# A change to a kernel

A Trainium2 kernel in raw Bass. Each change is traced through the code before it is run; then its result is given, and at the end why.

## The inputs

From the reference program:

~~~python
D_MODEL = 1024
BATCH = 1
SEQ = 512
DEPTH = 1
CHUNK = 64
ROPE_THETA = 10000.0
RMS_EPS = 1e-6
NEG_INF = -1e30
A_HEADS = 8
A_HEAD_DIM = 64
A_WIDTH = A_HEADS * A_HEAD_DIM
IDX_HEADS = 8
IDX_DIM = 64
IDX_ROPE_DIM = 32
TOPK_MAX = 256
SPARSE_Q_BLOCK = 32
B_HEADS = 8
B_NOPE_DIM = 64
B_ROPE_DIM = 32
B_QK_DIM = B_NOPE_DIM + B_ROPE_DIM
B_V_DIM = 64
B_WIDTH = B_HEADS * B_V_DIM
Q_LORA = 384
KV_LORA = 256
DENSE_Q_BLOCK = 128
D_MIX = A_WIDTH + B_WIDTH
IN_SPLITS = (A_WIDTH, A_WIDTH, A_WIDTH, A_WIDTH, IDX_HEADS * IDX_DIM, IDX_DIM, IDX_HEADS,
             Q_LORA, KV_LORA, B_ROPE_DIM, B_WIDTH)
D_IN = 4 * A_WIDTH + IDX_HEADS * IDX_DIM + IDX_DIM + IDX_HEADS + Q_LORA + KV_LORA + B_ROPE_DIM + B_WIDTH
DEPTH_2 = 4
N_MIXERS = 3
BLOCK = 128
N_BUCKETS = 32
MAX_DISTANCE = 128
N_BIAS_CH = 16
DA_HEADS = 8
DA_QK_DIM = 64
DA_V_DIM = 2 * DA_QK_DIM
SB_HEADS = 16
SB_DIM = D_MODEL // SB_HEADS
SW_Q_HEADS = 16
SW_KV_HEADS = 4
SW_DIM = 64
SW_WINDOW = 128
D_FF = 2752
def setup_inputs(seed=0):
    out = dict(first_inputs(seed))
    for name, value in second_inputs(seed + 1).items():
        if name != "x":
            out[name + "_2"] = value
    return out
def setup_inputs(seed=0):
    import zlib
    import numpy as np
    out = dict(_drawn_inputs(seed))
    spreads = {}
    factors = {'norm_gain': 3.956,
     'a_q_norm': 8.0,
     'a_k_norm': 8.0,
     'b_q_latent_norm': 8.0,
     'b_kv_latent_norm': 8.0,
     'b_q_norm': 8.0,
     'b_k_norm': 8.0,
     'sw_sinks_2': 64.0,
     'rel_bias_2': 2.798,
     'attn_norm_2': 8.0,
     'ffn_norm_2': 8.0,
     'da_lambda_2': 8.0,
     'da_subln_2': 8.0,
     'sw_w_qkv_2': 5.435,
     'ffn_conv_b_2': 8.0}
    for name, (base, spread) in spreads.items():
        noise = np.random.default_rng([zlib.crc32(name.encode()), seed]).standard_normal(out[name].shape)
        drawn = base * np.exp(spread * noise) if base else spread * noise
        out[name] = __import__('jax').numpy.asarray(drawn.astype(out[name].dtype))
    for name, factor in factors.items():
        out[name] = (out[name] * factor).astype(out[name].dtype)
    return out
~~~

## The kernel

This version passes the check below. Parts that the changes do not touch are left out, as marked.

~~~python
from contextlib import ExitStack
from itertools import chain as joined
import math
import numpy as np
import concourse.bass as bass
from concourse import mybir
F32 = mybir.dt.float32
F32R = mybir.dt.float32r
ALU = mybir.AluOpType
ACT = mybir.ActivationFunctionType
AX = mybir.AxisListType
P = 128
S = 512
# ... lines 14 to 33 left out
N_CH = 16
SLOTS = 3
LAST_DOWN = f"down{N_LAYERS - 1}"
TOKENS = (slice(0, S // 2), slice(S // 2, S))
RESULT = (slice(0, 4), slice(4, 6), slice(6, 8))
TOEP = 640
# ... lines 40 to 49 left out
MIXER = ("diff", "stick", "window", "diff")
# ... lines 51 to 71 left out
    def at(self, name, k):
        return self.base.get(name, 0) + k
# ... lines 74 to 78 left out
PAIRS_B = B_HEADS // 2
# ... lines 80 to 99 left out
TURNS_AFTER = (1, 0, 0, 0, 0, 0, 0, 0)
PAIRS_AFTER = (0, 1, 2, 2, 2, 2, 2, 1)
def some_after(table, unit, first=0):
    done = first + sum(table[:unit])
    return range(done, done + table[unit])
ROOTS = {"q_latent": (0, 0, TT), "q_b": (1, 0, 32), "kv_latent": (2, 32, TT), "k_b": (3, 32, 32),
         "k_a": (4, 0, 32), "q_a": (5, 32, 32)}
TILES = KT
QK_V = ("qk", "qk", "v") * 4
# ... lines 109 to 115 stand in the diff
WINDOW_V_UNIT = 5
HI_AT = {"diff": {3: (0, 1), 4: (1, 0), 5: (1, 2), 6: (2, 1), 7: (3, 0), 8: (3, 2), 9: (4, 1), 10: (5, 0),
                  11: (5, 2), 12: (6, 1), 13: (7, 0), 14: (8, 0)}}
HI_AT["stick"] = {**HI_AT["diff"], 14: (8, 1)}
HI_AT["window"] = {4: (0, 1), 5: (1, 2), 6: (4, 0), 7: (6, 0), 8: (7, 2)}
def plan_stages():
    def residual(parts):
        return {"piece": 4 * parts, "unit_ready": 8, "unit_taken": 8, "part_used": 4 * (parts - 1),
                "sq_ready": KT, "sq_added": KT - 1, "xh_ready": KT, "xl_ready": KT}
# ... lines 125 to 129 left out
    def mix(mixer):
        n = len(PIECES_OF[mixer])
        t = {"piece": n, "pu_ready": 2 * n, "pu_taken": 2 * n, "su_ready": 8 * TILES, "su_taken": 8 * TILES,
             "r_turned": 1, "rtok_ready": 1, "pv_done": TILES, "oh_ready": TILES, "ol_ready": TILES}
        heads = TILES if mixer == "diff" else 2 * TILES
        t.update({"turned": heads, "at_ready": heads})
        if mixer == "diff":
            t.update(exped=64, rl_ready=8, c1_ready=8, e1_scaled=32, normed=32, o_taken=8, osq_ready=8, osum_done=8,
                     ov_ready=8, oln_ready=8, ors_ready=8, on_ready=8)
# ... lines 139 to 144 stand in the diff
    rtok = {"r_turned": 1, "rtok_ready": 1}
    plan = [("first", {"xh_ready": KT, "xl_ready": KT, "sq_ready": KT, "sq_added": KT - 1}),
            ("norm_in", norm),
            ("index_q", linear(3, 8, **rtok)),
            ("latents_q", linear(1, 2)),
            ("expand_q", linear(2, UQ_UNITS)),
            ("latents_kv", linear(1, 2)),
            ("expand_kv", linear(1, KV_UNITS)),
# ... lines 153 to 170 left out
    stages, at = {}, {}
# ... lines 172 to 176 left out
def piece_ends(stages):
    ends = []
    for name, b in stages.items():
        for j in range(b.totals.get("piece", 0)):
            if name.startswith("mix"):
                ends.append(("pu_ready", b.at("pu_ready", 2 * j + 2)))
# ... lines 183 to 206 left out
def project_bank(m, unit):
    return m.turn[:, 512 * (unit - 2):512 * (unit - 1)] if unit in (2, 3) else m.ring[unit % 2][:]
def index_banks(m):
    return [m.turn[:, 0:512], m.turn[:, 512:1024], m.turn[:, 1024:1536], m.out[:]]
class Memory:
    def __init__(self, nc, ctx):
# ... lines 213 to 236 left out
        sq_at = end - 4096
        self.sq = self.at("sq", [P, 2, S], sq_at)
        self.y = self.at("y", [P, S], sq_at)
# ... lines 240 to 311 left out
        self.qt = [self.at(f"qt{i}", [P, S], o + 32768 + 2048 * i) for i in range(2)]
        self.kt = [self.at(f"kt{i}", [P, S], o + 36864 + 2048 * i) for i in range(2)]
        self.v = [self.at(f"v{i}", [P, TT, 256], o + 40960 + 4096 * i) for i in range(2)]
        self.e = [[self.at(f"e{i}{j}", [P, PACKED], o + 49152 + 10240 * i + 5120 * j) for j in range(2)]
                  for i in range(2)]
        self.aT = [self.at(f"aT{i}", [P, PACKED], o + 69632 + 5120 * i) for i in range(2)]
        self.toep = [self.at(f"toep{i}", [P, 2, S], o + 79872 + 4096 * i) for i in range(2)]
        self.ov = [self.at(f"ov{i}", [P, S], o + 88064 + 2048 * i) for i in range(2)]
        self.od = [self.at(f"od{i}", [P, S], o + 92160 + 2048 * i) for i in range(3)]
        self.z = [self.at(f"z{i}", [P, PACKED], o + 49152 + 5120 * i) for i in range(4)]
        self.sp = [self.at(f"sp{i}", [P, PACKED], o + 69632 + 5120 * i) for i in range(2)]
# ... lines 323 to 331 stand in the diff
        self.hl = self.at("hl", [P, F_TILES, S], o + 45056, F32R)
        self.taps = [[self.at(f"taps{i}{j}", [P, S], o + 90112 + 4096 * i + 2048 * j) for j in range(2)]
                     for i in range(2)]
        self.u = [self.at(f"u{j}", [P, S], sq_at + 2048 * j) for j in range(2)]
        assert end <= nc.sbuf_usable_end, (end, nc.sbuf_usable_end)
        def psum(name, width):
            return ctx.enter_context(nc.psum_tensor(name, [P, width], F32))
        self.ring = [psum(f"ring{i}", 512) for i in range(4)]
        self.turn = psum("turn", 1536)
# ... lines 341 to 348 left out
    def at(self, name, shape, offset, dt=F32):
        self.place[name] = offset
        return self.nc.alloc_sbuf_tensor_at(name, shape, dt, offset=offset)
# ... lines 352 to 363 left out
        ins = pe.matmul(out, stationary, moving, start=first and n == 0, stop=last and n == 2)
    return ins
def tensor_program(pe, m, st, plan):
# ... lines 367 to 376 left out
    def feature_group(slot, half, k, x, out):
        w = slice(k * 256 + half * P, k * 256 + (half + 1) * P)
# ... lines 379 to 383 left out
        for half in range(2):
# ... lines 385 to 391 left out
        for half in range(2):
# ... lines 393 to 399 left out
        for half in range(2):
# ... lines 401 to 405 left out
    def token_group(slot, t, k, out):
        w = slice(k * 256, (k + 1) * 256)
        tok = slice(t * P, (t + 1) * P)
# ... lines 409 to 413 left out
        for half in range(2):
# ... lines 415 to 424 left out
    def bias_diagonals(b):
        for lo, n in ((0, 512), (512, TOEP - 512)):
            ins = pe.matmul(m.turn[0:N_CH, lo:lo + n], m.relb[:], m.onehot[:, lo:lo + n], start=True, stop=True)
# ... lines 428 to 464 left out
    def index_turn(n):
        bank = index_bank(n)
        for t in range(TT):
            src = m.kdup[:, t, :] if n == 0 else m.q_i[:, t, n - 1, :]
            ins = pe.transpose(bank[:, t * P:(t + 1) * P], src, m.ident[:])
# ... lines 470 to 478 left out
    def expand_unit(b, n, j, t, lo, cols, width, tiles, sums=iter(()), first=True, last=True):
        if first:
            wait_unit_free(b, n)
        slot, tok = b.slot("piece", j, SLOTS), slice(t * P, (t + 1) * P)
        out = m.ring[b.slot("unit_ready", n, 4)][:, 0:cols]
        for i, (k, tile) in enumerate(tiles):
            w = slice(k * width + lo, k * width + lo + cols)
# ... lines 486 to 495 left out
    def heads(b):
        for j in range(6):
            wait_piece(b, j)
            slot, c = b.slot("piece", j, SLOTS), j % 2
            for t in range(TT):
                unit, tok = 2 * (j - c) + t, slice(t * P, (t + 1) * P)
# ... lines 502 to 504 left out
                for k in range(4):
                    w = slice(512 * k, 512 * k + 512)
# ... lines 507 to 516 left out
    def index_pair(k):
        f, i = k // (TT - 1), 1 + k % (TT - 1)
        pe.wait_ge(m["ix_taken"], f + 2)
        for j in range(2):
            part = slice(64 * j, 64 * j + 64)
# ... lines 522 to 556 left out
    def turn_heads(out, p, x, j):
        rows = B_QK if p < PAIRS_B else P
        for t in range(TT):
            if p < PAIRS_B:
                src = (m.q_b if x == "q" else m.k_b)[:, 2 * p + j, t, :]
            else:
                src = (m.q_a if x == "q" else m.k_a)[:, t, p - PAIRS_B, :]
            ins = pe.transpose(out[0:rows, t * P:(t + 1) * P], src, m.ident[:])
# ... lines 565 to 573 left out
        for n, unit in enumerate(GATES):
# ... lines 575 to 581 left out
    def attn(b, ob):
# ... lines 583 to 589 left out
        def scores(p):
            taken = UNITS[("prep", p, *pair_preps(p)[-1])] + 1 if p else 0
            pe.wait_ge(m["unit_taken"], b.at("unit_taken", taken))
            for j, i in pair_scores(p):
                if p < PAIRS_B:
                    q, k = m.qp[j][0:B_QK, :], m.kp[j][0:B_QK, :]
                else:
                    half = slice(64 * j, 64 * j + 64)
# ... lines 598 to 657 left out
    def residual(b, xs_of, parts, first=0, groups=4):
        split = "ol_ready" if len(parts) == 1 else "hl_ready"
        tiles = sum(parts)
        for g in range(first, groups):
            for c, nk in enumerate(parts):
# ... lines 663 to 665 left out
                for half in range(2):
# ... lines 667 to 669 left out
                    for k in range(nk):
                        w = slice(k * 256 + half * P, k * 256 + (half + 1) * P)
# ... lines 672 to 684 left out
    def last_features(b, nb):
        def part(unit, c, half, tok):
# ... lines 687 to 690 left out
            for k in range(DOWN_K[c]):
                w = slice(k * 256 + half * P, k * 256 + (half + 1) * P)
# ... lines 693 to 701 left out
        for c in range(len(DOWN_K)):
            wait_piece(b, 3 * len(DOWN_K) + c)
            for _ in part(6, c, 0, slice(0, S)):
# ... lines 705 to 718 left out
    def project(b, mixer, nb):
        yield from first_piece(b, nb, "pu_ready")
        for p, kind in list(enumerate(PIECES_OF[mixer]))[1:]:
# ... lines 722 to 725 left out
            for half in range(2):
                unit = 2 * p + half
                if unit >= 4:
                    pe.wait_ge(m["pu_taken"], b.at("pu_taken", unit - 1 if unit >= 6 else unit - 3))
                out = project_bank(m, unit)
# ... lines 731 to 741 left out
                ins.then_inc(m["pu_ready"], 1)
                yield
    EARLY = 5
    def early_out(b, mb, ol):
# ... lines 746 to 749 left out
        for u in range(4):
            if u % 2 == 0:
                wait_piece(b, u // 2)
            if u < 2:
                pe.wait_ge(m["pu_taken"], mb.at("pu_taken", mb.totals["pu_taken"] - 1 + u))
            else:
                pe.wait_ge(m["su_taken"], mb.at("su_taken", mb.totals["su_taken"] - 3 + u))
# ... lines 757 to 763 left out
                    ins.then_inc(m["unit_ready"], 1)
                yield
    def score_pair(b, t, i, qs, ks, lo, n):
        for j in range(2):
            u = 8 * t + 2 * i + j
            if u < 2:
                pe.wait_ge(m["unit_taken"], b.at("unit_taken", 0))
            else:
                pe.wait_ge(m["su_taken"], b.at("su_taken", u - 1))
# ... lines 773 to 778 stand in the diff
        return ins
    class Work:
        def __init__(self, *parts):
            self.quanta, self.done = joined(*parts), 0
        def fill(self, n):
            for _ in range(n):
                next(self.quanta, None)
            self.done += n
        def fill_to(self, n):
            self.fill(max(0, n - self.done))
# ... lines 789 to 791 left out
    def mix_diff(b, nb, ob):
        work, starts = Work(project(b, "diff", nb), early_out(ob, b, m.ol)), STARTS["diff"]
        def turn(h):
            pe.wait_ge(m["at_ready"], b.at("at_ready", h))
            if h == 0:
                pe.wait_ge(m["pu_taken"], b.at("pu_taken", 4))
# ... lines 798 to 801 left out
        def pv(h):
            pe.wait_ge(m["at_ready"], b.at("at_ready", h + 1))
            pe.wait_ge(m["ov_ready"], b.at("ov_ready", h))
            pe.wait_ge(m["pu_taken"], b.at("pu_taken", V_UNIT[h // 2] + 1))
# ... lines 806 to 813 left out
        for t in range(TILES):
            work.fill_to(starts[t])
            pe.wait_ge(m["pu_taken"], b.at("pu_taken", K_UNIT[t] + 1))
            for i in range(TT):
                score_pair(b, t, i, m.qt[t % 2], m.kt[t % 2], 0, CAUSAL_W[i])
# ... lines 819 to 834 left out
    def mix_stick(b, nb, ob):
        work, starts = Work(project(b, "stick", nb), early_out(ob, b, m.ol)), STARTS["stick"]
        def turn(h):
            pe.wait_ge(m["arg_ready"], b.at("arg_ready", h + 1))
            pe.wait_ge(m["at_ready"], b.at("at_ready", h))
            if h == 0:
                pe.wait_ge(m["pu_taken"], b.at("pu_taken", 4))
            turn_blocks(m.z[h % 4], [x for i in range(TT) for x in CAUSAL_TURN[i]]).then_inc(m["turned"], 1)
        def pv(h):
            pe.wait_ge(m["at_ready"], b.at("at_ready", 2 * h + 2))
            pe.wait_ge(m["ol_ready"], b.at("ol_ready", h))
            pe.wait_ge(m["pu_taken"], b.at("pu_taken", V_UNIT[h // 2] + 1))
# ... lines 847 to 853 left out
        for t in range(TILES + 1):
            if t < TILES:
# ... lines 856 to 858 left out
                pe.wait_ge(m["pu_taken"], b.at("pu_taken", K_UNIT[t] + 1))
                for i in range(TT):
                    score_pair(b, t, i, m.qt[t % 2], m.kt[t % 2], 0, CAUSAL_W[i])
# ... lines 862 to 871 left out
    def mix_window(b, nb, ob):
        work, starts = Work(project(b, "window", nb), early_out(ob, b, m.ol)), STARTS["window"]
        def turn(h):
            pe.wait_ge(m["at_ready"], b.at("at_ready", h))
            pe.wait_ge(m["normed"], b.at("normed", TT * (h + 1)))
            if h == 0:
                pe.wait_ge(m["pu_taken"], b.at("pu_taken", 4))
            turn_blocks(m.e_w[h % 4], [x for i in range(TT) for x in BAND_TURN[i]]).then_inc(m["turned"], 1)
        def pv(h):
            pe.wait_ge(m["at_ready"], b.at("at_ready", 2 * h + 2))
            pe.wait_ge(m["ol_ready"], b.at("ol_ready", h))
            pe.wait_ge(m["pu_taken"], b.at("pu_taken", WINDOW_V_UNIT + 1))
            for i in range(TT):
                for kk in range(max(i - 1, 0), i + 1):
                    at, c = kk * 256 + (i - kk) * P, 64 * (h // 2)
                    for j in range(2):
                        ins = pe.matmul(m.out[64 * j:64 * j + 64, i * P:(i + 1) * P], m.v_w[:, kk, c:c + 64],
                                        m.at_w[j][:, at:at + P], start=kk == max(i - 1, 0), stop=kk == i)
            ins.then_inc(m["pv_done"], 1)
# ... lines 891 to 900 stand in the diff
            if t >= 2:
                pv(t - 2)
            if 1 <= t < TILES + 1:
                if t == 1:
                    work.fill(3)
                turn(2 * t - 2)
                work.fill(2)
                turn(2 * t - 1)
                work.fill(2 if t < TILES else 3)
        work.finish()
    def up(b, nb):
# ... lines 912 to 916 left out
        slot, unit = b.slot("piece", LAST, SLOTS), 2 * LAST
        wait_unit_free(b, unit + 1)
        for k in range(KT):
            w = slice(k * P, (k + 1) * P)
# ... lines 921 to 923 left out
    for name in plan:
# ... lines 925 to 943 left out
        elif name.startswith("mix"):
            run = {"diff": mix_diff, "stick": mix_stick, "window": mix_window}[MIXER[int(name[-1])]]
# ... lines 946 to 955 left out
def pool_program(pool, m, st, n_pieces):
# ... lines 957 to 971 left out
    for p in range(1, n_pieces):
# ... lines 973 to 979 left out
        for q in range(4):
            part = slice(512 * q, 512 * q + 512)
            ins = pool.tensor_tensor(m.wlo[slot][:, part], m.raw[slot][:, part], m.whi[slot][:, part].bitcast(F32),
                                     ALU.subtract)
        ins.then_inc(m["lo_done"], 1)
        for k, half in between.get(p, ()):
# ... lines 986 to 1013 left out
def scalar_program(act, m, d, st, plan, n_pieces, out):
    def split_hi(b, j):
# ... lines 1016 to 1019 left out
        act.activation(m.whi[p % SLOTS][:], m.raw[p % SLOTS][:], ACT.Copy).then_inc(m["hi_done"], 1)
    def split_x(b, k, gain):
        act.activation(m.xh[:, k, :], m.h[:, k, :], ACT.Copy,
# ... lines 1023 to 1028 left out
    def first(b):
        act.preload_act_table_set("natural_log_exp_and_others")
        act.wait_ge(m["gain_landed"], 16)
        for k in range(KT):
            if k % 2 == 0:
                q = k // 2
                part = slice(512 * q, 512 * q + 512)
                act.wait_ge(m[f"first_landed{q}"], 16)
                act.activation(m.whi[0][:, part], m.raw[0][:, part], ACT.Copy).then_inc(m["first_hi"], 1)
# ... lines 1038 to 1050 left out
        n, at, groups = ROOTS[name]
# ... lines 1052 to 1060 left out
    def spread_diagonals():
        act.wait_ge(m["row_stored"], 32)
        for name, n in (("diag", TOEP), ("band", 384)):
            src = bass.AP(tensor=d[f"{name}_row"].tensor, offset=0, ap=[[n, N_CH], [0, P], [1, n]])
            act.dma_start(d[f"{name}_store"], src).then_inc(m["bias_stored"], 16)
    def latent_tile(b, u, k):
        gain = m.cols[:, C_LATENT + k:C_LATENT + k + 1]
        act.wait_ge(m["unit_ready"], b.at("unit_ready", u + 1))
        unit = m.ring[b.slot("unit_ready", u, 4)]
        act.activation(m.ct_h[k][:], unit[:], ACT.Copy, scale=gain).then_inc(m["ct_hi"], 1)
# ... lines 1071 to 1085 left out
    def take_tokens(b, u, dst, lo):
        act.wait_ge(m["unit_ready"], b.at("unit_ready", u + 1))
        for t in range(2 * (u % 2), 2 * (u % 2) + 2):
            unit = m.ring[b.slot("unit_ready", u, 4)][:, 256 * (t % 2):256 * (t % 2) + 256]
            ins = act.activation(dst[:, t, lo:lo + 256], unit, ACT.Copy, scale=m.rtok[:, t:t + 1])
# ... lines 1091 to 1098 left out
        for u, unit in enumerate((2, 3, 6, 7)):
# ... lines 1100 to 1112 left out
    def expand_q(b):
# ... lines 1114 to 1116 left out
        for n in range(UQ_UNITS):
            j, t = divmod(n, TT)
            act.wait_ge(m["unit_ready"], b.at("unit_ready", n + 1))
            act.activation(m.q_b[:, 4 * j:4 * j + 4, t, :],
                           m.ring[b.slot("unit_ready", n, 4)][:, 0:384].rearrange("p (h c) -> p h c", c=B_QK),
                           ACT.Copy, scale=m.latent_scale[:, 1, t:t + 1]).then_inc(m["unit_taken"], 1)
# ... lines 1123 to 1128 left out
    def expand_kv(b):
# ... lines 1130 to 1132 left out
        for n in range(KV_UNITS):
# ... lines 1134 to 1137 left out
            act.activation(m.k_b[:, 4 * half:4 * half + 4, t, 0:B_NOPE], unit[:, :, 0:B_NOPE], ACT.Copy, scale=scale)
            act.activation(m.v_b[:, t, 256 * half:256 * half + 256].rearrange("p (h c) -> p h c", c=64),
                           unit[:, :, B_NOPE:128], ACT.Copy, scale=scale).then_inc(m["unit_taken"], 1)
# ... lines 1141 to 1157 left out
    def heads(b):
        def take(u):
            x, t = (m.k_a, m.q_a, m.v_a)[u // 4], u % 4
            act.wait_ge(m["unit_ready"], b.at("unit_ready", u + 1))
            act.activation(x[:, t], m.ring[b.slot("unit_ready", u, 4)][:].rearrange("p (f c) -> p f c", c=P), ACT.Copy,
# ... lines 1163 to 1193 left out
    def attn(b):
# ... lines 1195 to 1200 left out
        def take_turned(p, j):
# ... lines 1202 to 1204 left out
            act.activation(m.at_1[j][:], m.turn[:, 0:PACKED], ACT.Copy).then_inc(m["at_ready"], 1)
        def out_high(p):
            act.wait_ge(m["o_taken"], b.at("o_taken", p + 1))
            act.activation(m.o1h[(p + 4) % 8][:], m.ot[p % 2][:], ACT.Copy).then_inc(m["oh_ready"], 1)
# ... lines 1209 to 1224 left out
    def load_bias(h):
        src = bass.AP(tensor=d["diag_store"].tensor, offset=2 * h * P * TOEP + P - 1,
                      ap=[[TOEP - 1, P], [P * TOEP, 2], [1, S]])
        act.dma_start(m.toep[h % 2][:], src).then_inc(m[f"toep{h % 2}"], 16)
# ... lines 1229 to 1232 left out
    def tile_exps(b, t, i, e, widths, offs):
        for j in range(2):
            act.wait_ge(m["su_taken"], b.at("su_taken", 8 * t + 2 * i + j + 1))
# ... lines 1236 to 1238 left out
    def mix_diff(b, layer):
# ... lines 1240 to 1244 left out
        for t in range(TILES + 2):
            hi_at(b, "diff", t, 0)
            if 1 <= t < TILES + 1:
# ... lines 1248 to 1250 left out
                act.activation(m.aT[(t - 1) % 2][:], m.turn[:, 0:PACKED], ACT.Copy).then_inc(m["at_ready"], 1)
            if 2 <= t:
                h = t - 2
                act.wait_ge(m["on_ready"], b.at("on_ready", h + 1))
                act.activation(m.oh[:, h, :], m.od[h % 3][:], ACT.Copy, scale=scale).then_inc(m["oh_ready"], 1)
# ... lines 1256 to 1274 left out
    def take_out(b, t):
        act.wait_ge(m["pv_done"], b.at("pv_done", t + 1))
        act.activation(m.oh[:, t, :], m.out[:], ACT.Copy).then_inc(m["oh_ready"], 1)
    def mix_stick(b):
        act.dma_start(m.strict[:], d["strict"]).then_inc(m["strict_landed"], 16)
        split_hi(b, 2)
        def softplus(h):
            t, j = divmod(h, 2)
            sp = m.sp[j][:]
            act.wait_ge(m["su_taken"], b.at("su_taken", 8 * t + 7 + j))
# ... lines 1285 to 1291 left out
        def above_zero(h):
            act.wait_ge(m["su_taken"], b.at("su_taken", 8 * (h // 2) + 7 + h % 2))
# ... lines 1294 to 1314 left out
            if t >= SUMS_AHEAD:
                weights(2 * t - 1)
            if t == TILES - 1:
                above_zero(2 * t + 1)
            if t >= 1:
                take_out(b, t - 1)
            hi_at(b, "stick", t, 2)
    def mix_window(b):
        for q in range(4):
# ... lines 1324 to 1331 stand in the diff
                act.wait_ge(m["pv_done"], b.at("pv_done", h // 2))
            act.activation(m.at_w[h % 2][:], m.turn[:, 0:896], ACT.Copy).then_inc(m["at_ready"], 1)
        for t in range(TILES + 2):
            hi_at(b, "window", t, 0)
            if t < TILES:
                for i in range(TT):
                    tile_exps(b, t, i, lambda j: m.e_w[2 * (t % 2) + j], BAND_W, BAND_OFF)
# ... lines 1339 to 1345 stand in the diff
                weights(2 * t - 2)
                weights(2 * t - 1)
            hi_at(b, "window", t, 2)
    def residual(b, parts, gain, mixer=False):
        if parts > 1:
            act.preload_act_table_set("natural_log_exp_and_others")
        for g in range(4):
            for c in range(parts):
                if not (mixer and g == 0):
                    split_hi(b, g * parts + c + 2)
            for k in (2 * g, 2 * g + 1):
                act.wait_ge(m["unit_taken"], b.at("unit_taken", k + 1))
                if gain is not None:
                    split_x(b, k, gain)
# ... lines 1360 to 1362 left out
                else:
                    square(b, k)
                    act.activation(m.h[:, k, :], m.h[:, k, :], ACT.Copy,
                                   scale=m.cols[:, C_FINAL + k:C_FINAL + k + 1]).then_inc(m["gained"], 1)
    def last_end(b, nb, fb):
        k = KT - 1
        for half, tok in enumerate(TOKENS):
# ... lines 1370 to 1372 left out
            act.activation(m.h[:, k, tok], m.h[:, k, tok], ACT.Copy,
# ... lines 1374 to 1419 left out
def vector_program(dve, m, st, plan):
    class Steps:
        n = 0
        def done(self, ins):
            ins.then_inc(m["dve_step"], 1)
            self.n += 1
        def settle(self):
            dve.wait_ge(m["dve_step"], self.n)
    own = Steps()
    by_vector = vector_pieces(st)
    def chain(ins):
        own.done(ins)
        own.settle()
    def split_lo(b, k, gain):
        dve.wait_ge(m["xh_ready"], b.at("xh_ready", k + 1))
        dve.scalar_tensor_tensor(m.xl[:, k, :], m.h[:, k, :], m.cols[:, gain + k:gain + k + 1],
                                 m.xh[:, k, :].bitcast(F32), ALU.mult, ALU.subtract).then_inc(m["xl_ready"], 1)
# ... lines 1437 to 1447 left out
    def first(b):
        dve.memset(m.ones[:], 1.0).then_inc(m["set_up"], 1)
        for k in range(KT):
            if k % 2 == 0:
                part = slice(256 * k, 256 * k + 512)
                dve.wait_ge(m["first_hi"], k // 2 + 1)
                dve.tensor_tensor(m.wlo[0][:, part], m.raw[0][:, part], m.whi[0][:, part].bitcast(F32),
                                  ALU.subtract).then_inc(m["first_lo"], 1)
# ... lines 1456 to 1462 left out
    def bias_diagonals():
# ... lines 1464 to 1470 left out
        for slot, layer in enumerate(l for l in range(N_LAYERS) if MIXER[l] == "diff"):
            ins = dve.scalar_tensor_tensor(m.neg_lam[:, slot:slot + 1], m.lam_sum[:, 2 * slot + 1:2 * slot + 2],
                                           -lambda_init(layer), m.lam_sum[:, 2 * slot:2 * slot + 1],
                                           ALU.add, ALU.subtract)
# ... lines 1475 to 1491 left out
    def rope(x_all, x1, x2, cos2, sin_2, sin_1, t0, t1a, t1b, t0a, t0b, to=None):
        to_1, to_2 = to or (x1, x2)
        own.done(dve.tensor_tensor(t0, x_all, cos2, ALU.mult))
        own.done(dve.tensor_tensor(t1a, x2, sin_2, ALU.mult))
        own.done(dve.tensor_tensor(t1b, x1, sin_1, ALU.mult))
        own.settle()
        own.done(dve.tensor_tensor(to_1, t0a, t1a, ALU.subtract))
        own.done(dve.tensor_tensor(to_2, t0b, t1b, ALU.add))
        own.settle()
    def newton(name):
        n, at, groups = ROOTS[name]
        part = slice(at, at + groups)
# ... lines 1504 to 1508 left out
    def head_sums(name, squared, sq, width):
        n, at, groups = ROOTS[name]
        part = slice(at, at + groups)
# ... lines 1512 to 1524 left out
    def gain_tables(tables, trig, half, gains):
        w = 2 * half
        for table, at in zip(tables, gains):
            row = lambda lo, n: m.rows[:, at + lo:at + lo + n].unsqueeze(1).broadcast_to([P, TT, n])
            own.done(dve.tensor_tensor(table[:, :, 0:w], trig[:, :, 0:w], row(0, w), ALU.mult))
            own.done(dve.tensor_tensor(table[:, :, w:w + half], trig[:, :, w:w + half], row(half, half), ALU.mult))
            own.done(dve.tensor_tensor(table[:, :, w + half:2 * w], trig[:, :, w:w + half], row(0, half), ALU.mult))
        own.settle()
    def latent_low(b, u, k):
        dve.wait_ge(m["ct_hi"], {4: 2, 2: 4, 3: 6, 0: 8, 1: 10}[k])
        dve.scalar_tensor_tensor(m.ct_l[k][:], ring(b, u)[:], m.cols[:, C_LATENT + k:C_LATENT + k + 1],
                                 m.ct_h[k][:].bitcast(F32), ALU.mult, ALU.subtract).then_inc(m["unit_taken"], 1)
    def index_q(b):
        latent_low(b, 0, 4)
        wait_unit(b, 1)
        dve.tensor_copy(m.misc_f[0:MISC, :], m.ring[1][0:MISC, :]).then_inc(m["unit_taken"], 1)
# ... lines 1541 to 1549 left out
        own.done(dve.tensor_scalar(m.wsc[:], m.misc[:, :, 64:72], float((IDX_DIM * IDX_HEADS) ** -0.5), None, ALU.mult))
# ... lines 1551 to 1556 left out
        own.done(dve.tensor_copy(m.kdup[:, :, 0:64], ki))
        own.done(dve.tensor_copy(m.kdup[:, :, 64:128], ki))
# ... lines 1559 to 1561 left out
        rope(kr, kr[:, :, 0:16], kr[:, :, 16:32], table[:, :, 0:32], table[:, :, 32:48], table[:, :, 48:64],
             t0, t1[:, :, 0:16], t1[:, :, 16:32], t0[:, :, 0:16], t0[:, :, 16:32],
             to=(m.kr[:, :, 0:16], m.kr[:, :, 16:32]))
# ... lines 1565 to 1575 left out
        at = ROOTS[name][1]
# ... lines 1577 to 1582 left out
    def index():
        n = 0
        for k in range(INDEX_PAIRS):
            f, i = k // (TT - 1), 1 + k % (TT - 1)
            for j in range(2):
                h = 2 * f + j
                dve.wait_ge(m["ix_taken"], INDEX_TURNS + n + 1)
                src, w = m.relu[j][i - 1][:], m.wsc[:, i, h:h + 1]
                if h == 0:
                    ins = dve.tensor_scalar(m.acc[i][:], src, w, None, ALU.mult)
                else:
                    dve.wait_ge(m["acced"], n if j else n - 2 * (TT - 1) + 2)
                    ins = dve.scalar_tensor_tensor(m.acc[i][:], src, w, m.acc[i][:], ALU.mult, ALU.add)
# ... lines 1596 to 1598 left out
        for i in range(1, TT):
            diag = m.acc[i][:, P * i:P * i + P]
            own.done(dve.tensor_tensor(diag, diag, m.chunk[:, 3 * P:S], ALU.subtract))
        own.settle()
    def query_norm(name, x):
        chain(dve.tensor_copy(m.q_norm[:, x, :], newton(name)))
    def key_norm(name, x):
        norms = newton(name)
        own.done(dve.tensor_tensor(x[:, :, :, 0:B_NOPE].rearrange("p h t c -> p (h t) c"),
                                   x[:, :, :, 0:B_NOPE].rearrange("p h t c -> p (h t) c"),
                                   norms.unsqueeze(2).broadcast_to([P, 32, B_NOPE]), ALU.mult))
        own.done(dve.tensor_tensor(x[:, :, :, B_NOPE:B_QK], m.kr[:].unsqueeze(1).broadcast_to([P, B_HEADS, TT, B_ROPE]),
                                   norms.rearrange("p (h t) -> p h t", t=TT).unsqueeze(3).broadcast_to(
                                       [P, B_HEADS, TT, B_ROPE]), ALU.mult))
        own.settle()
# ... lines 1614 to 1656 left out
        dve.tensor_tensor(m.gate[:, (u + 4) % 8, :], ring(b, unit)[:], m.r[:], ALU.mult).then_inc(m["unit_taken"], 1)
    def gates(b):
        dve.wait_ge(m["unit_taken"], b.at("unit_taken", 0))
        for n, unit in enumerate(GATES):
# ... lines 1661 to 1676 left out
    def pick_round(t):
        left = [m.acc[i][:] if t == 0 else m.mask[:, BLOCK_OFF[i]:BLOCK_OFF[i] + CAUSAL_W[i]] for i in range(1, TT)]
        own.settle()
        for i in range(1, TT):
            own.done(dve.max(m.w8[:, i - 1, :], left[i - 1]))
        own.settle()
        for i in range(1, TT):
            own.done(dve.match_replace(m.mask[:, BLOCK_OFF[i]:BLOCK_OFF[i] + CAUSAL_W[i]], m.w8[:, i - 1, :],
                                       left[i - 1], PICKED))
    def make_mask():
        own.settle()
        own.done(dve.tensor_copy(m.mask[:, 0:P], m.chunk[:, 3 * P:S]))
        own.done(dve.tensor_scalar(m.mask[:, P:PACKED], m.mask[:, P:PACKED], PICKED / 2, BIG, ALU.is_gt, ALU.mult))
        own.settle()
    def attn(b):
# ... lines 1692 to 1716 left out
        def low(p):
            f = (p + 4) % 8
            dve.wait_ge(m["oh_ready"], b.at("oh_ready", p + 1))
            dve.tensor_tensor(m.o1l[f][:], m.ot[p % 2][:], m.o1h[f][:].bitcast(F32),
                              ALU.subtract).then_inc(m["ol_ready"], 1)
# ... lines 1722 to 1747 left out
    def take_v(b, unit, v, half):
        dve.wait_ge(m["pu_ready"], b.at("pu_ready", unit + 1))
        dve.tensor_tensor(v[:, 2 * half:2 * half + 2, :], project_bank(m, unit).rearrange("p (t c) -> p t c", t=2),
                          rtok_spread(half, 256), ALU.mult).then_inc(m["pu_taken"], 1)
    def take_feature(b, unit, dst, factor):
        dve.wait_ge(m["pu_ready"], b.at("pu_ready", unit + 1))
        dve.scalar_tensor_tensor(dst[:], project_bank(m, unit), factor, m.r[:], ALU.mult,
                                 ALU.mult).then_inc(m["pu_taken"], 1)
    def take_qk_v(b, unit, factor):
# ... lines 1757 to 1763 left out
        elif n % 2 == 0:
            take_feature(b, unit, m.qt[n // 2], factor)
        else:
            take_feature(b, unit, m.kt[n // 2], 1.0)
    def mix_diff(b, layer):
# ... lines 1769 to 1774 left out
        for t in range(TILES + 2):
            if t < TILES:
# ... lines 1777 to 1779 left out
                for i in range(TT):
                    for j in range(2):
                        u, n = 8 * t + 2 * i + j, CAUSAL_W[i]
                        dve.wait_ge(m["su_ready"], b.at("su_ready", u + 1))
                        dve.tensor_tensor_reduce(block(t, j, i), m.ring[2 + j][:, 0:n],
                                                 m.toep[t % 2][:, j, 3 * P - P * i:S], 1.0, 3e38, ALU.add, ALU.min,
                                                 m.nmax[:, t % 2, j, i:i + 1]).then_inc(m["su_taken"], 1)
# ... lines 1787 to 1795 left out
            if 2 <= t:
                h = t - 2
                dve.wait_ge(m["oh_ready"], b.at("oh_ready", h + 1))
                dve.scalar_tensor_tensor(m.ol[:, h, :], m.od[h % 3][:], scale, m.oh[:, h, :].bitcast(F32), ALU.mult,
                                         ALU.subtract).then_inc(m["ol_ready"], 1)
# ... lines 1801 to 1827 left out
    def take_low(b, t):
        dve.wait_ge(m["oh_ready"], b.at("oh_ready", t + 1))
        dve.tensor_tensor(m.ol[:, t, :], m.out[:], m.oh[:, t, :].bitcast(F32), ALU.subtract).then_inc(m["ol_ready"], 1)
    def mix_stick(b):
# ... lines 1832 to 1834 left out
        def sums(h):
# ... lines 1836 to 1838 left out
            for i in range(TT):
                at = slice(BLOCK_OFF[i], BLOCK_OFF[i] + CAUSAL_W[i])
# ... lines 1841 to 1843 left out
            dve.tensor_tensor(z[:], z[:], sp[:], ALU.subtract).then_inc(m["arg_ready"], 1)
        for t in range(TILES + 2):
            if SUMS_AHEAD <= t < TILES + 1:
                sums(2 * t - 2)
            if t < TILES:
                if t >= 2:
                    dve.wait_ge(m["turned"], b.at("turned", 2 * t - 2))
                for i in range(TT):
                    for j in range(2):
                        u, n = 8 * t + 2 * i + j, CAUSAL_W[i]
                        dve.wait_ge(m["su_ready"], b.at("su_ready", u + 1))
                        dve.tensor_tensor(m.z[(2 * t + j) % 4][:, BLOCK_OFF[i]:BLOCK_OFF[i] + n], m.ring[2 + j][:, 0:n],
                                          m.strict[:, S - n:S], ALU.add).then_inc(m["su_taken"], 1)
# ... lines 1857 to 1870 left out
                take_qk_v(b, 3 * t + 4, 0.125)
    def mix_window(b):
        def take(unit):
            if unit >= 12:
                return
            if unit == 4:
                take_rtok(b)
            if unit in (4, 5):
                take_v(b, unit, m.v_w, unit - 4)
# ... lines 1880 to 1895 stand in the diff
                dve.wait_ge(m["exped"], b.at("exped", 8 * t + 8))
            dve.wait_ge(m["sunk"], b.at("sunk", h + 1))
            dve.tensor_tensor(m.lsum[:, t % 2, j, :], m.lsum[:, t % 2, j, :], m.lsink[:, t % 2, j, :],
                              ALU.add).then_inc(m["lsum"], 1)
            dve.wait_ge(m["lsum"], b.at("lsum", h + 1))
            dve.reciprocal(m.rl[:, t % 2, j, :], m.lsum[:, t % 2, j, :]).then_inc(m["rl_ready"], 1)
            dve.wait_ge(m["rl_ready"], b.at("rl_ready", h + 1))
            for i in range(TT):
                row = m.e_w[h % 4][:, BAND_OFF[i]:BAND_OFF[i] + BAND_W[i]]
# ... lines 1905 to 1910 stand in the diff
                if t >= 2:
                    dve.wait_ge(m["turned"], b.at("turned", 2 * t - 2))
                for i in range(TT):
                    for j in range(2):
                        u, (lo, n) = 8 * t + 2 * i + j, BAND[i]
                        dve.wait_ge(m["su_ready"], b.at("su_ready", u + 1))
                        dve.tensor_tensor_reduce(m.e_w[2 * (t % 2) + j][:, BAND_OFF[i]:BAND_OFF[i] + n],
                                                 m.ring[2 + j][:, 0:n], m.wbias[:, 2 * t + j, 256 - n:256], 1.0,
                                                 m.neg_sinks[:, 2 * t + j:2 * t + j + 1], ALU.add, ALU.min,
# ... lines 1920 to 1935 stand in the diff
        slot = p % SLOTS
        dve.wait_ge(m["hi_done"], p)
        dve.tensor_tensor(m.wlo[slot][:], m.raw[slot][:], m.whi[slot][:].bitcast(F32),
                          ALU.subtract).then_inc(m["own_lo"], 1)
    def last_residual(b, nb):
        chain(dve.memset(m.eps[:], EPS))
        for k in range(KT - 1):
            wait_unit(b, k)
            dve.tensor_tensor(m.h[:, k, :], ring(b, k)[:], m.h[:, k, :], ALU.add).then_inc(m["unit_taken"], 1)
# ... lines 1945 to 1948 left out
        for half, tok in enumerate(TOKENS):
# ... lines 1950 to 1975 left out
                dve.tensor_tensor(m.h[:, k, :], ring(b, k)[:], m.h[:, k, :], ALU.add).then_inc(m["unit_taken"], 1)
# ... lines 1977 to 1984 left out
        signal, before = (("tap1", "tap2"), ("tap0", "tap1"))[shift - 1]
# ... lines 1986 to 1988 left out
    def up(b, layer):
        for t in range(UP_PIECES):
# ... lines 1991 to 1999 left out
                dve.tensor_tensor(m.u[g][:], ring(b, 2 * t + g)[:], m.r[:], ALU.mult).then_inc(m["unit_taken"], 1)
# ... lines 2001 to 2012 left out
            dve.tensor_tensor(m.hl[:, t, :], y[:], m.hh[:, t, :].bitcast(F32), ALU.subtract).then_inc(m["hl_ready"], 1)
    def last_up(b, taps):
        n, low, high = 2 * LAST, slice(0, HALF), slice(HALF, P)
        dve.wait_ge(m["unit_ready"], b.at("unit_ready", n + 2))
        dve.tensor_tensor(m.u[0][:], ring(b, n)[:], m.r[:], ALU.mult).then_inc(m["unit_taken"], 2)
# ... lines 2018 to 2029 left out
        dve.tensor_tensor(m.hh[high, LAST, :], y, m.hh[low, LAST, :].bitcast(F32),
                          ALU.subtract).then_inc(m["hl_ready"], 1)
# ... lines 2032 to 2060 left out
def build(nc, d, out, stop=None):
# ... lines 2062 to 2069 left out
    d["diag_store"] = nc.dram_tensor("diag_store", [N_CH, P, TOEP], F32).ap()
# ... lines 2071 to 2114 left out
def mixer_pieces(mixer, w):
    if mixer == "window":
# ... lines 2117 to 2125 left out
def weight_pieces(x):
# ... lines 2127 to 2141 left out
    for l in range(N_LAYERS):
        name = {"diff": "da", "stick": "sb", "window": "sw"}[MIXER[l]]
# ... lines 2144 to 2182 left out
    half = dims // 2
# ... lines 2184 to 2198 left out
    before = (i[None] < i[:, None]).astype(np.float32)
# ... lines 2200 to 2220 left out
~~~

## The check

Each version is built for the chip and then run in the instruction-level simulator with its race detector on. The run must end, and the outputs must be finite and agree with the reference within bounds. A version can fail by a data race, a semaphore race, a deadlock, NaN or inf, wrong values, a read of memory that it has not written, or a refusal by the build. The simulator fills memory that was never written with NaN and refuses most reads of bytes that still belong to an earlier tile.

## Change 1, to the kernel above

~~~diff
--- before.py
+++ after.py
@@ -109,7 +109,7 @@
 PIECES_OF = {"diff": QK_V, "stick": QK_V, "window": ("k", "q", "v", "q", "q", "q")}
 SUMS_AHEAD = 2
 STARTS = {"diff": (24, 47, 70, 92, 115, 139, 163, 184), "stick": (24, 46, 68, 91, 115, 139, 163, 181),
-          "window": (30, 44, 60, 68, 76, 84, 92, 100)}
+          "window": (33, 46, 60, 68, 76, 84, 92, 100)}
 K_UNIT = [6 * (t // 2) + 2 * (t % 2) + 1 for t in range(TILES)]
 V_UNIT = [6 * g + 5 for g in range(TILES // 2)]
 WINDOW_Q_UNIT = [2, 3] + [t + 4 for t in range(2, TILES)]
@@ -139,6 +139,7 @@
         elif mixer == "stick":
             t.update(absed=16, expabs=16, lned=16, above_ready=16, scanned=64, arg_ready=16)
         else:
+            t.update(q_high=16, q_low=16, k_high=8, k_low=8)
             t.update(exped=64, sunk=16, lsum=16, rl_ready=16, normed=64)
         return t
     norm = {"sq_summed": 1, "var_ready": 1, "lnv_ready": 1, "rs_ready": 1, "newton": 2, "r_ready": 1}
@@ -323,9 +324,12 @@
         self.aT_s = [self.at(f"aT_s{i}", [P, PACKED], o + 79872 + 5120 * i) for i in range(2)]
         self.above = self.at("above", [P, PACKED], o + 90112)
         self.strict = self.at("strict", [P, S], o + 95232)
-        self.kd = self.at("kd", [P, 4, S], o + 36864)
+        self.kd = [self.at(f"kd{g}", [P, 2, S], o + (36864, 40960, 88064, 92160)[g], F32R) for g in range(4)]
+        self.qw = [[self.at(f"qw0{j}", [P, S], o + 14336 + 16384 * j, F32R) for j in range(2)],
+                   [self.at(f"qw1{j}", [P, S], sq_at + 2048 * j, F32R) for j in range(2)]]
         self.v_w = self.at("v_w", [P, TT, 256], o + 45056)
         self.e_w = [self.at(f"e_w{i}", [P, 896], o + 49152 + 3584 * i) for i in range(4)]
+        self.kn = [self.at(f"kn{u}", [P, S], o + 49152 + 3584 * (2 + u)) for u in range(2)]
         self.at_w = [self.at(f"at_w{i}", [P, 896], o + 63488 + 3584 * i) for i in range(2)]
         self.wbias = self.at("wbias", [P, N_CH, 256], o + 70656)
         self.hh = self.at("hh", [P, F_TILES, S], o, F32R)
@@ -773,6 +777,16 @@
             part = slice(64 * j, 64 * j + 64)
             pe.matmul(m.ring[2 + j][:, 0:n], qs[part, i * P:(i + 1) * P], ks[part, lo:lo + n],
                       start=True, stop=True).then_inc(m["su_ready"], 1)
+    def stacked_pair(b, t, i, qs, ks, lo, n):
+        for j in range(2):
+            u = 8 * t + 2 * i + j
+            if u < 2:
+                pe.wait_ge(m["unit_taken"], b.at("unit_taken", 0))
+            else:
+                pe.wait_ge(m["su_taken"], b.at("su_taken", u - 1))
+            out, q = m.ring[2 + j][:, 0:n], qs[j][:, i * P:(i + 1) * P]
+            pe.matmul(out, q, ks[:, 0, lo:lo + n], start=True, stop=False)
+            pe.matmul(out, q, ks[:, 1, lo:lo + n], start=False, stop=True).then_inc(m["su_ready"], 1)
     def turn_blocks(src, places):
         for at, to in places:
             ins = pe.transpose(m.turn[:, to:to + P], src[:, at:at + P], m.ident[:])
@@ -891,10 +905,11 @@
         for t in range(TILES + 2):
             if t < TILES:
                 work.fill_to(starts[t])
-                pe.wait_ge(m["pu_taken"], b.at("pu_taken", WINDOW_Q_UNIT[t] + 1))
+                pe.wait_ge(m["q_low"], b.at("q_low", 2 * t + 2))
+                pe.wait_ge(m["k_low"], b.at("k_low", 2 * (t // 2) + 2))
                 for i in range(TT):
                     lo, n = BAND[i]
-                    score_pair(b, t, i, m.qt[t % 2], m.kd[:, t // 2, :], lo, n)
+                    stacked_pair(b, t, i, m.qw[t % 2], m.kd[t // 2], lo, n)
                     work.fill(1)
             elif t == TILES:
                 work.fill(4)
@@ -1324,8 +1339,23 @@
             src = bass.AP(tensor=d["band_store"].tensor, offset=4 * q * P * 384 + P - 1,
                           ap=[[383, P], [P * 384, 4], [1, 256]])
             act.dma_start(m.wbias[:, 4 * q:4 * q + 4, :], src).then_inc(m["wbias_landed"], 16)
+        def keys_high(g):
+            act.wait_ge(m["pu_taken"], b.at("pu_taken", g // 2 + 1))
+            for to in range(2):
+                act.activation(m.kd[g][64 * to:64 * to + 64, 0, :], m.kn[g // 2][64 * (g % 2):64 * (g % 2) + 64, :],
+                               ACT.Copy).then_inc(m["k_high"], 1)
+        def queries_high(t):
+            act.wait_ge(m["pu_taken"], b.at("pu_taken", WINDOW_Q_UNIT[t] + 1))
+            if t >= 2:
+                act.wait_ge(m["su_ready"], b.at("su_ready", 8 * t - 8))
+            for j in range(2):
+                half = slice(64 * j, 64 * j + 64)
+                act.activation(m.qw[t % 2][j][half, :], m.qt[t % 2][half, :], ACT.Copy).then_inc(m["q_high"], 1)
         split_hi(b, 2)
+        keys_high(0)
+        queries_high(0)
         split_hi(b, 3)
+        keys_high(1)
         def weights(h):
             act.wait_ge(m["turned"], b.at("turned", h + 1))
             if h >= 2:
@@ -1339,7 +1369,12 @@
                 for j in range(2):
                     act.activation(m.lsink[:, t % 2, j, :], m.nmax[:, t % 2, j, :], ACT.Exp,
                                    bias=m.sinks[:, 2 * t + j:2 * t + j + 1]).then_inc(m["sunk"], 1)
+            if t == 0:
+                keys_high(2)
+                keys_high(3)
             hi_at(b, "window", t, 1)
+            if t + 1 < TILES:
+                queries_high(t + 1)
             if 2 <= t:
                 take_out(b, t - 2)
             if 1 <= t < TILES + 1:
@@ -1880,16 +1915,19 @@
             elif unit >= 2:
                 take_feature(b, unit, m.qt[unit % 2], -0.125)
             else:
-                dve.wait_ge(m["pu_ready"], b.at("pu_ready", unit + 1))
-                for g in range(2):
-                    src = slice(64 * g, 64 * g + 64)
-                    for to in range(2):
-                        ins = dve.tensor_tensor(m.kd[64 * to:64 * to + 64, 2 * unit + g, :], project_bank(m, unit)[src, :],
-                                                m.r[src, :], ALU.mult)
-                        if (g, to) != (1, 1):
-                            own.done(ins)
-                own.settle()
-                ins.then_inc(m["pu_taken"], 1)
+                take_feature(b, unit, m.kn[unit], 1.0)
+        def keys_low(g):
+            dve.wait_ge(m["k_high"], b.at("k_high", 2 * g + 2))
+            half = slice(64 * (g % 2), 64 * (g % 2) + 64)
+            for to in range(2):
+                dve.tensor_tensor(m.kd[g][64 * to:64 * to + 64, 1, :], m.kn[g // 2][half, :],
+                                  m.kd[g][half, 0, :].bitcast(F32), ALU.subtract).then_inc(m["k_low"], 1)
+        def queries_low(t):
+            dve.wait_ge(m["q_high"], b.at("q_high", 2 * t + 2))
+            for j in range(2):
+                half, other = slice(64 * j, 64 * j + 64), slice(64 - 64 * j, 128 - 64 * j)
+                dve.tensor_tensor(m.qw[t % 2][j][other, :], m.qt[t % 2][half, :],
+                                  m.qw[t % 2][j][half, :].bitcast(F32), ALU.subtract).then_inc(m["q_low"], 1)
         def normalise(h):
             t, j = divmod(h, 2)
             if j == 0:
@@ -1905,6 +1943,8 @@
                 dve.tensor_scalar(row, row, m.rl[:, t % 2, j, i:i + 1], None, ALU.mult).then_inc(m["normed"], 1)
         for unit in range(3):
             take(unit)
+        keys_low(0)
+        queries_low(0)
         dve.wait_ge(m["wbias_landed"], 64)
         for t in range(TILES + 2):
             if t < TILES:
@@ -1920,16 +1960,23 @@
                                                  m.nmax[:, t % 2, j, i:i + 1]).then_inc(m["su_taken"], 1)
             if t == 0:
                 take(3)
+                keys_low(1)
             if t == 1:
                 take(5)
             if 1 <= t < TILES + 1:
                 normalise(2 * t - 2)
             if t < TILES and t != 1:
                 take(t + 5 if t else 4)
+            if t == 0:
+                keys_low(2)
+                keys_low(3)
+                queries_low(1)
             if 1 <= t < TILES + 1:
                 normalise(2 * t - 1)
             if t == 1:
                 take(6)
+            if 1 <= t < TILES - 1:
+                queries_low(t + 1)
             if 2 <= t:
                 take_low(b, t - 2)
     def piece_low(p):
~~~

### Trace

1. The diff, hunk by hunk.
- `STARTS["window"]`: first two work counts go 30 to 33 and 44 to 46.
- `plan_stages`: new totals q_high 16, q_low 16, k_high 8, k_low 8.
- `Memory`: `kd` becomes four F32R buffers [P,2,S]. `qw[0]` sits at o+14336 and o+30720, `qw[1]` at sq_at. `kn` sits in the places of `e_w[2]` and `e_w[3]`.
- Tensor: `stacked_pair` issues two accumulating matmuls into ring[2+j], with waits on q_low and k_low.
- Scalar: `keys_high` and `queries_high` are added before and inside the loop.
- Vector: `take` of units 0 and 1 writes `kn`; `keys_low` and `queries_low` are added.

2. Are the totals right? `queries_high` and `queries_low` run for t = 0..7, two increments each: 16. The key functions run for g = 0..3, two each: 8. All four match. The semaphore creation and total are left out.

3. Arithmetic. `qw[..][j]` holds the high part on its half and the low part on the other. `kd[g][:,0]` is the high key on both halves and `kd[g][:,1]` the low key. The two matmuls add q_hi·k_hi + q_lo·k_hi, then q_hi·k_lo + q_lo·k_lo: the whole product. The first has start=True and the second start=False, in one bank with nothing between them. Tile t uses heads 2t and 2t+1, so key head t//2, which is `m.kd[t // 2]`. `kn[g // 2]` with half g%2 is that head.

4. Operand rules. `keys_low` reads `kn[half]` and `kd[g][half, 0]`, starting on the same partition; `queries_low` reads `qt[half]` and `qw[..][half]`, also the same. The VectorE quadrant hang of the Trainium skill ("VectorE: DVE Perf Modes") does not arise. Outputs start at 0 or 64. The matmul reads F32R on both sides and writes fp32 PSUM, at most 256 columns.

5. Space. kd[0] and kd[1] cover 36864..45056, where `v_w` starts. kd[2] and kd[3] cover 88064..96256; `wbias` is 70656..87040. The feed-forward `hl` (if 22 tiles, to 90112) and `taps` lie there, but `keys_high(2)` waits for pu_taken, which follows projection matmuls that come after the down projection in PE order. The stick mixer's `above` and `strict` are a layer older. The lines placing smaller window tensors are left out.

6. Does `kn` die before `e_w[2]` is written? That write is in Vector's t = 1. `keys_low(2)` and `keys_low(3)` in t = 0 wait for k_high 8, so every ScalarE read is complete. The t = 1 write also waits for su_ready 9, which PE gives only after q_low 4, incremented behind the last `keys_low`.

7. `qw` reuse. `queries_high(t)` waits for su_ready 8t-8: for t = 2 that is 8, all of tile 0; for t = 7 it is 48, tiles 0..5. `queries_low` follows through q_high. If `oh` and `ol` start at o and o+16384, `qw[0]` is their tile 7. `take_out(7)` waits for pv_done 8, after the scores of tile 6, the last reader, and `take_low(7)` follows. `qw[1]` shares `sq`; the squares behind r are consumed before pu_taken can move.

8. `qt` reuse. take(6) in Vector's t = 1 overwrites qt[0]; `queries_low(0)` had waited for q_high 2. take(7) in t = 2 overwrites qt[1] after `queries_low(1)`. take(11) in t = 6 precedes `queries_low(7)`. These reads are ordered.

9. Start-up. PE fills 33 quanta, then waits q_low 2 and k_low 2. Vector: take(0), take(1), take(2), `keys_low(0)` (k_high 2), `queries_low(0)` (q_high 2). Scalar: `split_hi(b, 2)`, `keys_high(0)`, `queries_high(0)` on pu_taken 3. No score is needed, so this starts. For t = 1 PE waits q_low 4, which lies behind take(4) and thus pu_ready 5. The Trainium skill does not count quanta; the starts suggest about 8 a unit, so unit 4 ends near 40, below 46.

10. Does Scalar block at t = 1? `queries_high(2)` waits pu_taken 7, take(6), and stands before `weights(0)`. PE's turn(1) waits at_ready 1, given by `weights(0)`. So unit 6 must be issued before turn(1). PE has by then 46 + 4 in the scores, `work.fill(3)`, `work.fill(2)`: 55 quanta. At exactly 8 per unit, unit 6 would end at 56, one short, and the engines would lock.

11. How exact is that 8? The yields in `first_piece` and in lines 731 to 741 are left out. The passing code bounds them: `early_out` with EARLY = 5 appears to read output tile 4 only after pv(4), and unit 11 is ready by quantum 100, so the project part lies between about 92 and 100 and unit 6 ends between about 52 and 60. The printed lines do not settle 55 against 56. With the old 44 PE would have had only 53 quanta there; the raise by two is what unit 6 at 54 or 55 needs. Step 9 needs only about 40, so it gives no other reason for the raise.

12. Middle trips. `queries_high(t+1)` needs unit t+5 issued before turn(2t-1). At t = 2 PE has 60 + 4 + 2 = 66 against about 64; at t = 5, 90 against 88; at t = 6, 98 against 96. Within the fills, unit 7 waits pu_taken 6 (take(5), after the t = 1 scores), and unit 8 waits pu_taken 7. Both are met. The old take order already required unit t+5 before turn(2t-1) for t of 2 or more, since normalise(2t-1) follows the take.

13. Weight splits. `hi_at` for piece 4 at (0,1) needs pu_ready 4, issued within the first 33 quanta. Piece 5 at (1,2) needs pu_ready 6, near quantum 48, and PE passes 50 in the scores of t = 1. Neither closes a cycle.

14. Weighing. Memory order, arithmetic and operands close. The only serious risk is the cycle of step 10, hanging on one or two quanta in unseen lines; the raised start leans towards it being met. The riskiest new access is the reuse of `qw` two tiles later, closed by `act.wait_ge(m["su_ready"], b.at("su_ready", 8 * t - 8))`. The forecast is a pass, with deadlock as the main alternative.

Verdict before the run: it passes the check (chance of passing: 63 in 100).

### Result

The version deadlocked.

~~~text
DeadlockException: Deadlock detected!
simulate(): machine quiescent with 20 timeline(s) still parked — deadlock:
  core 0 I-1361: parked on SemWait { wait: SyncWait { sync_type: semaphore, id: 121, ant_name: Some("hi_done"), wait_mode: sem_ge_imm, wait_value: Some(127), wait_reg: None }, receive_overhead_ns: 35 }
  core 0 I-17741: parked on SemWait { wait: SyncWait { sync_type: semaphore, id: 154, ant_name: Some("at_ready"), wait_mode: sem_ge_imm, wait_value: Some(41), wait_reg: None }, receive_overhead_ns: 12 }
  core 0 I-3489: parked on SemWait { wait: SyncWait { sync_type: semaphore, id: 179, ant_name: Some("pu_taken"), wait_mode: sem_ge_imm, wait_value: Some(55), wait_reg: None }, receive_overhead_ns: 4 }
[cut]
~~~

## Trying a fix

Step 10 found this cycle. With window bases of likely 40 and 48, at_ready 41 is turn(1) and pu_taken 55 is `queries_high(2)` before `weights(0)`. The hi_done line (127) waits behind; the rest is cut. Moving the split after both `weights` calls needs no quantum count.

~~~diff
--- before.py
+++ after.py
@@ -1374,6 +1374,4 @@
                 keys_high(3)
             hi_at(b, "window", t, 1)
-            if t + 1 < TILES:
-                queries_high(t + 1)
             if 2 <= t:
                 take_out(b, t - 2)
@@ -1381,4 +1379,6 @@
                 weights(2 * t - 2)
                 weights(2 * t - 1)
+            if t + 1 < TILES:
+                queries_high(t + 1)
             hi_at(b, "window", t, 2)
     def residual(b, parts, gain, mixer=False):
~~~

`weights(0)` now frees turn(1). PE then reaches `fill_to` at 60 quanta before it waits for q_low 6, where the old code already needed pu_taken 7. Vector reaches take(6) after `normalise(1)`, so it does not need the moved split. Later trips follow the same order, and the `qw` and `qt` waits stay. A hidden overlap with small tensors on left-out lines, or wrong values, remains the main risk. A pass is likelier. Chance of passing: 77 in 100.

The patched version passed the check.

The run confirms that the split behind both `weights` calls ends the cycle; the patched version was not run on a chip. Trips 2 to 6 move too, though only trip 1 showed the fault, so the next tile's split gives up its chance to run ahead of `take_out` and `weights`. The bases 40 and 48, and `hi_done` 127 as a wait behind the cycle, rest on left-out lines. Vector's wait for unit 6 in `take(6)`, which closes the cycle, is read from the code, since the rest of the message is cut. The patch kept the new starts 33 and 46; the old 30 and 44 were not run with the moved call.

## Why change 1 failed

An in-order engine may wait only for work that its peers can reach without what stands behind that wait. Before the change ScalarE had no printed wait on `pu_taken` ahead of `weights(0)` in `mix_window`, and TensorE asked for `take(6)` only at the scores of tile 2, after `fill_to` 60. The rule comes from the code's waits. The Trainium skill's "Debugging Trainium Hangs" lists unsatisfiable waits as a cause of hangs, so a chip would likely hang too.

The trace in hindsight. Step 10 found the right cycle. Step 11 argued it away: it granted that the printed lines do not settle 55 against 56, yet took the raise from 44 to 46 as a sign that unit 6 ends at 54 or 55. A presumed intent stood in for a count, against the trace's own estimate of 8 per unit.

Step 12 came close to the evidence. It noted that the old order demanded unit t+5 before `turn(2t-1)` "for t of 2 or more", but did not ask why tile 1 differs. Vector's `if t < TILES and t != 1:` and the later `if t == 1:` with `take(6)` put that take after `normalise(1)`. The passing code therefore never needed unit 6 before `turn(1)`. The new ScalarE wait added that need in exactly the excepted trip, with no slack shown. Step 14's "leans towards it being met" had no line behind it. The patched version passed with the starts unchanged, so the order of ScalarE's calls was enough to mend.

To carry over. When a wait is added in front of work that another in-order engine needs, check every trip, and first the one that the existing code treats as a special case. Compare the quanta issued by then with the unit the wait demands, and do not read a changed constant as proof that they suffice.
